# A change to a kernel

A Trainium2 kernel in raw Bass. Each change is traced through the code before it is run; then its result is given, and at the end why.

## The inputs

From the reference program:

~~~python
D_MODEL = 1024
BATCH = 1
SEQ = 512
DEPTH = 2
ATTN_WIDTH = D_MODEL // 2
RNN_WIDTH = D_MODEL - ATTN_WIDTH
DIFF_HEAD_DIM = 64
N_DIFF_HEADS = ATTN_WIDTH // (2 * DIFF_HEAD_DIM)
V_HEAD_DIM = 2 * DIFF_HEAD_DIM
ROT_DIM = DIFF_HEAD_DIM // 4
ROPE_THETA = 500000.0
LRU_BLOCK = 64
N_LRU_BLOCKS = RNN_WIDTH // LRU_BLOCK
CONV_WIDTH = 4
LRU_C = 8.0
D_FF = 4 * D_MODEL
PLE_DIM = 256
Q_BLOCK = 128
EPS = 1e-6
IN_WIDTH = 3 * ATTN_WIDTH + 2 * RNN_WIDTH
GRID_W = 64
CTX_LEN = 256
N_MIXERS = 3
F32 = jnp.float32
M_EXPAND = 2
M_DI = M_EXPAND * D_MODEL
M_HEADDIM = 64
M_NH = M_DI // M_HEADDIM
M_NG = 8
M_HPG = M_NH // M_NG
M_NS = 128
M_CONV_W = 5
M_CHUNK = 128
M_CONV_CH = M_DI + 2 * M_NG * M_NS
M_IN = M_DI + M_CONV_CH + 2 * M_NH
A_HEADDIM = 64
A_NH = D_MODEL // A_HEADDIM
A_NKV = 4
A_REP = A_NH // A_NKV
A_W = A_NH * A_HEADDIM
A_KW = A_NKV * A_HEADDIM
A_IN = 2 * A_W + 2 * A_KW
A_QBLOCK = 128
ROPE_BASE = 10000.0
S_DI = D_MODEL
S_GROUP = 16
S_NG = S_DI // S_GROUP
def setup_inputs(seed=0):
    out = dict(first_inputs(seed))
    for name, value in second_inputs(seed + 1).items():
        if name != "x":
            out[name + "_2"] = value
    return out
def setup_inputs(seed=0):
    import zlib
    import numpy as np
    out = dict(_drawn_inputs(seed))
    spreads = {}
    factors = {'lam_q': 4.287,
     'b_gate_a': 8.0,
     'b_gate_x': 8.0,
     'g_ple': 7.429,
     'ctx_2': 4.517,
     'norm_w_2': 6.307,
     'final_norm_w_2': 23.142,
     'm_conv_b_2': 7.127,
     'm_d_2': 200.0,
     'm_norm_w_2': 8.0,
     'a_q_norm_2': 8.0,
     'a_k_norm_2': 8.0}
    for name, (base, spread) in spreads.items():
        noise = np.random.default_rng([zlib.crc32(name.encode()), seed]).standard_normal(out[name].shape)
        drawn = base * np.exp(spread * noise) if base else spread * noise
        out[name] = jnp.asarray(drawn.astype(out[name].dtype))
    for name, factor in factors.items():
        out[name] = (out[name] * factor).astype(out[name].dtype)
    return out
~~~

## The kernel

This version passes the check below. Parts that the changes do not touch are left out, as marked.

~~~python
import math
from contextlib import ExitStack
import numpy as np
import concourse.bass as bass
from concourse import mybir
F32 = mybir.dt.float32
F32R = mybir.dt.float32r
BF16 = mybir.dt.bfloat16
I32 = mybir.dt.int32
ALU = mybir.AluOpType
ACT = mybir.ActivationFunctionType
AX = mybir.AxisListType
P = 128
DEPTH = 2
D = 1024
KB = D // P
S = 512
TILE = 2048
TM = 256
# ... lines 20 to 32 left out
CTX = 256
T = CTX + S
HALF = T // 2
GROUPS, HPG, HD, NS = 8, 4, 64, 128
MDI = GROUPS * HPG * HD
CHUNK = 128
NC = T // CHUNK
CTX_CHUNKS = CTX // CHUNK
TAPS, CW = 5, T + 2
KVH, REP = 4, 4
QH = KVH * REP
T_LAYERS = DEPTH * LAYER_TILES
# ... lines 45 to 50 stand in the diff
TWO_PI_1, TWO_PI_2 = 6.28125, 0.0019350051879882812
TWO_PI_3 = 2 * math.pi - TWO_PI_1 - TWO_PI_2
MAGIC = 12582912.0
def sbuf_map(nc, top):
    base = 16 * 1024 + 128
    def at(name, kib, shape, dt=F32):
        return nc.alloc_sbuf_tensor_at(name, shape, dt, offset=base + int(kib * 1024))
    return at
class Chain:
    def __init__(self, eng, sem, base=0):
        self.eng, self.sem, self.base, self.n = eng, sem, base, 0
    def __call__(self, ins):
        self.n += 1
        ins.then_inc(self.sem, 1)
        self.eng.wait_ge(self.sem, self.base + self.n)
def build(nc, io, stage=2):
    NT = io["wstream"].shape[0]
    at = sbuf_map(nc, None)
    wraw = at("wraw", 0, [P, 2, TILE])
    whi = at("whi", 16, [P, 2, TILE], F32R)
    wlo = at("wlo", 32, [P, 2, TILE], F32R)
# ... lines 72 to 89 left out
    ident = at("ident", 202, [P, P])
# ... lines 91 to 99 left out
    misc = at("misc", 206.75, [P, 16])
# ... lines 101 to 123 left out
    inhi = at("inhi", 48, [P, KB, T], F32R)
    inlo = at("inlo", 72, [P, KB, T], F32R)
# ... lines 126 to 141 left out
    xte = at("xte", 147.375, [P, NC, 2, HPG, HD])
    wdec = at("wdec", 184.375, [P, HPG, P])
    offs = at("offs", 186.375, [P, 2, HPG, HD])
    stmp = at("stmp", 188.375, [P, HPG, HD])
    acc = at("acc", 189.375, [P, T])
    rs2 = at("rs2", 186.375, [P, T])
    tab = at("tab", 192.375, [P, 10 * NC, 32])
# ... lines 149 to 156 left out
    tabg = at("tabg", 205.5, [P, 10 * NC, HPG])
    cpg = at("cpg", 206.4375, [P, 24])
    mng = at("mng", 206.5625, [P, 2])
    dtw = [at(f"dtw{i}", 174 + 1.5 * i, [P, NC, 64]) for i in range(8)]
# ... lines 161 to 167 stand in the diff
    cosT = at("cosT", 190, [P, S])
    sinT = at("sinT", 192, [P, S])
    rt2 = at("rt2", 194, [P, 2, S])
    bones = at("bones", 198, [P, P])
# ... lines 172 to 190 stand in the diff
    hfin = at("hfin", 120, [P, KB, S])
    hspill = nc.dram_tensor("hspill", (P, KB, T), F32, kind="Internal").ap() if stage > 1 else None
    ps = nc.alloc_psum_tensor("ps", [P, 8, 512], F32)
    TWO = lambda s: ps[:, 2 * s:2 * s + 2, :]
    def sem(name):
        return nc.alloc_semaphore(name)
    wfree, wsplit, tile_done, pool_go, wraw_read = (sem(n) for n in (
        "wfree", "wsplit", "tile_done", "pool_go", "wraw_read"))
    wland = [sem(f"wland{i}") for i in range(2)]
    cst = sem("cst_loaded")
    init_a, init_d = sem("init_a"), sem("init_d")
    layer_go = sem("layer_go")
    lw = [sem(f"layer_weights{i}") for i in range(2)]
# ... lines 204 to 208 left out
    Ls = {n: sem("L_" + n) for n in LN}
    lo_num, hi_num = Ls[LN[0]].num, Ls[LN[-1]].num
    assert hi_num - lo_num == len(LN) - 1
    out_s = sem("out_stored")
    ld2, ldc, spill, ld3, ldm = sem("params2_loaded"), sem("ctx_loaded"), sem("residual_dma"), sem("att_tables"), sem("d_loaded")
    a2, d2 = sem("act_step2"), sem("dve_step2")
    n_sq, n_ss, n_rt, n_rs, n_x = sem("norm_squares"), sem("norm_sums"), sem("norm_root"), sem("norm_rstd"), sem("norm_x")
    in_v = sem("in_scaled")
    in_t, in_hi, in_lo = sem("in_normed"), sem("in_hi"), sem("in_lo")
    dt_p, dt_a, dt_d = sem("dt_pe"), sem("dt_act"), sem("dt_dve")
    blk_ps = sem("block_sums")
    z_t, z_rd, x_rd, o_rd = sem("z_tanh"), sem("z_read"), sem("conv_in_read"), sem("out_read")
    cv_c, cv_t, cv_r, pads = sem("conv_done"), sem("conv_tanh"), sem("conv_silu"), sem("pads_zero")
    pre_ps, tok_r, ck_r, tabg_r = sem("tokens_turned"), sem("tokens_held"), sem("C_held"), sem("group_tables")
    xte_r, st_ps, sc_r, scan_r = sem("x_to_end"), sem("chunk_states"), sem("states_held"), sem("states_scanned")
    la_ps, ex_r, off_ps, offs_r = sem("log_decay"), sem("decay"), sem("off_sums"), sem("off_held")
    W_r, y_ps, y_rd = sem("weights_ready"), sem("y_sums"), sem("y_read")
    uh_r, u_r, sqz_r, acc_r2 = sem("u_hi"), sem("u_ready"), sem("y_squares"), sem("y_squares_added")
# ... lines 227 to 238 stand in the diff
    PREV_B = [SLOT_B[1], None, SLOT_B[3], SLOT_B[4], SLOT_B[5], SLOT_B[0]]
    CREDIT = 2
    def first_tile(l):
        return l * LAYER_TILES
# ... lines 243 to 246 left out
    def _(sp):
        for dst, name in ((h, "x"), (cvec, "cvec"), (lpall, "lparams")):
            sp.dma_start(dst[:, :, :], io[name]).then_inc(cst, 16)
        for dst, a, b in ((ident, 0, 128), (rperm, 128, 256), (misc, 256, 272), (maskf, 272, 400)):
# ... lines 251 to 267 left out
    def _(pool):
        pool.sem_inc(wfree, CREDIT)
        with pool.Fori(0, NT // 2) as i:
            for s in range(2):
                pool.wait_ge(wland[s], i * 16 + 16)
                pool.wait_ge(tile_done, i * 2 + (s + 1))
# ... lines 274 to 277 left out
                for n in range(PIECES):
                    c = slice(n * (TILE // PIECES), (n + 1) * (TILE // PIECES))
                    pool.wait_ge(wraw_read, i * 2 * PIECES + (s * PIECES + n + 1))
                    ins = pool.tensor_tensor(wlo[:, s, c], wraw[:, s, c], whi[:, s, c].bitcast(F32), ALU.subtract)
# ... lines 282 to 289 left out
    def _(pe):
# ... lines 291 to 371 left out
            def rope(m):
                n = rope_n[0]
                rope_n[0] += 1
                pe.wait_ge(L["rope_rd"], n - 1) if n >= 2 else pe.wait_ge(L["gate_t"], 8)
                pe.wait_ge(L["proj_r"], m // 2 + 1)
                pe.matmul(ps[:, 6 + n % 2, :], rperm[:, :], proj[:, m, :], start=True, stop=True
                          ).then_inc(L["rope_ps"], 1)
# ... lines 379 to 390 left out
            def scores(n):
                hd, qb = units[n]
                p, w = n % 2, (qb + 1) * P
                if n < 2:
                    pe.wait_ge(L["v_r"], 2 * n + 2)
                else:
                    pe.wait_ge(L["exp_r"], 2 * (n - 1))
                pe.wait_ge(L["rope_r"], 8)
                for c in range(2):
                    q = proj[64 * c:64 * c + 64, Q0 + hd, qb * P:(qb + 1) * P]
                    pe.matmul(ps[:, 2 * p + c, 0:w], q, proj[64 * c:64 * c + 64, K0 + hd, 0:w], start=True, stop=False)
                    mm = pe.matmul(ps[:, 2 * p + c, qb * P:w], identb[:, :], maskb[:, :], start=False, stop=True)
                mm.then_inc(L["qk_r"], 1)
# ... lines 404 to 486 left out
        def done_wait(k):
            pe.wait_ge(tile_done, k + (1 + CREDIT))
# ... lines 489 to 501 left out
        def dense(s, off, width, src, kbs, last, q, read, kwait=None, parts=(0, 1)):
            hi, lo = src
            if read:
                read()
            N = 3 * len(kbs)
            for group_of in ([parts] if len(parts) == 2 else [[x] for x in parts]):
                n = 0
                for i, kb in enumerate(kbs):
                    if kwait:
                        kwait(kb)
                    c = off(i)
                    for a, b in ((whi, hi), (wlo, hi), (whi, lo)):
                        for half in group_of:
                            mm = pe.matmul(ps[0:width, q + half, 0:HALF], a[:, s, c:c + width],
                                           b[:, kb, half * HALF:(half + 1) * HALF], start=(n == 0), stop=(n == N - 1))
                        n += 1
            if 1 in parts:
                mm.then_inc(tile_done if last else blk_ps, 1)
        IN, U = (inhi, inlo), (uh, ul)
        EIGHT = range(KB)
        def wait_split(k):
            pe.wait_ge(wsplit, k + 1)
# ... lines 524 to 544 left out
        def group(g, last):
# ... lines 546 to 627 left out
            dense(T_G0 % 2, lambda i: i * TM + P, P, IN, EIGHT, True, 2, lambda: pe.wait_ge(z_rd, g * 2 + 1))
# ... lines 629 to 640 left out
            for j in range(KB):
                if j >= 2:
                    read = lambda: pe.wait_ge(o_rd, g * 8 + (8 + j - 1))
                elif last:
# ... lines 645 to 647 left out
                dense((T_G0 + k) % 2, lambda i: i * D + j * P, P, U, range(2), j == KB - 1, 2 - 2 * (j % 2), read)
# ... lines 649 to 652 left out
        pe.wait_ge(y_rd, 6 * GROUPS + 6)
        for half in range(2):
            mm = pe.matmul(ps[:, 6 + half, 0:HALF], ones[:, :], acc[:, half * HALF:(half + 1) * HALF],
                           start=True, stop=True)
# ... lines 657 to 669 stand in the diff
            read()
            q = 2 * (unit % 2)
            order = [(m, kb) for kb in EIGHT for m in range(2)]
            if not kwait:
                order.sort(key=lambda x: x[0])
            for m, kb in order:
                if kwait and m == 0:
                    kwait(kb)
                c = kb * TM + m * P
                for i, (a, b) in enumerate(((whi, hi), (wlo, hi), (whi, lo))):
                    mm = pe.matmul(ps[:, q + m, :], a[:, k % 2, c:c + P], b[:, kb, t0:t0 + S],
# ... lines 681 to 783 stand in the diff
        L = Ls
        A = act.activation
        act.wait_ge(cst, CST)
        A(small[:, 0:16], cvec[:, :, :].rearrange("p a b -> p (a b)"), ACT.Tanh, scale=0.5).then_inc(init_a, 1)
# ... lines 788 to 791 left out
        A(ropeC[:, :], ropeC[:, :], ACT.Sin, scale=-1.0, bias=misc[:, 2:3]).then_inc(init_a, 1)
        act.wait_ge(init_d, INIT_D)
        with act.Fori(0, DEPTH) as l:
            st = Chain(act, L["a_step"])
            def tile_wait(k):
                act.wait_ge(tile_done, l * LAYER_TILES + (k + 1 + CREDIT))
# ... lines 798 to 801 left out
            A(small[:, 8:12], small[:, 4:8], ACT.Exp, scale=-1.0).then_inc(L["lsa"], 1)
            def rounded(j, g):
                for b in (2 * j, 2 * j + 1):
                    A(uhi[:, b, :], h[:, b, :], ACT.Copy, scale=lp[:, g + b:g + b + 1]).then_inc(L["uhi_r"], 1)
            def squared(n, j, tmp):
# ... lines 807 to 810 left out
                A((tmp if j else acc2)[:, :, :], h[:, 2 * j:2 * j + 2, :], ACT.Square).then_inc(L["sq_r"], 1)
# ... lines 812 to 815 left out
            def norm_root(n):
# ... lines 817 to 819 left out
                A(rstd[:, :], ps[:, 4, :], ACT.Sqrt, scale=1.0 / D, bias=misc[:, 0:1]).then_inc(L["sqrt_r"], 1)
# ... lines 821 to 845 left out
            for n in range(8):
                act.wait_ge(L["gate_ps"], n + 1)
                A((ga if n < 4 else gi)[:, n % 4, :], ps[:, 6 + n % 2, :], ACT.Tanh, scale=0.5,
                  bias=small[:, 16 + n:17 + n]).then_inc(L["gate_t"], 1)
# ... lines 850 to 862 left out
            def exps(n):
# ... lines 864 to 867 left out
                for c in range(2):
                    A(pexp[:, p, c, 0:w], ps[:, 2 * p + c, 0:w], ACT.Exp, bias=small[:, 44 + 2 * p + c:45 + 2 * p + c],
                      accum_out=small[:, 48 + 2 * p + c:49 + 2 * p + c]).then_inc(L["exp_r"], 1)
            def head_out(hd):
# ... lines 872 to 925 left out
        def done_wait(k):
            act.wait_ge(tile_done, k + (1 + CREDIT))
        def halves(x):
            return x.rearrange("p (a n) -> p a n", a=2)
        for dst, src in ((p2[:, :], io["params2"]), (triF[:, :], io["consts2"][:, 0:128]),
                         (triB[:, :], io["consts2"][:, 128:256]),
                         (masktmp[:, :, :].rearrange("p a b -> p (a b)"), io["consts2"][:, 256:512]),
                         (drow[:, :], io["m_d"].partition_broadcast(P)),
                         (arow[:, :], io["m_a_log"].partition_broadcast(P))):
# ... lines 935 to 999 left out
        def group(g, last):
            kt = g * G_TILES + T_G0
            blk0 = g * 10 + 2
# ... lines 1003 to 1018 left out
            for c in range(NC):
                act.wait_ge(st_ps, g * 6 + (c + 1))
                q = 4 + (c + 2) % 4
                for slots, d in ((SLOT_F, 0), (SLOT_B, 1)):
                    if c in slots:
                        ins = A(ast[:, slots[c], :], ps[:, q, d * 256:(d + 1) * 256], ACT.Copy)
                ins.then_inc(sc_r, 1)
            def decays(c):
# ... lines 1027 to 1029 left out
                for d in range(2):
                    for r in range(HPG):
                        ins = A(ebuf[:, d, r, :], ps[:, 4 + d, r * P:(r + 1) * P], ACT.Exp,
                                bias=tabg[:, K_NB + 2 * c + d, r:r + 1])
                ins.then_inc(ex_r, 1)
            def u_hi(half):
                act.wait_ge(y_rd, g * 6 + (6 + 3 * half + 3))
                for m in range(2):
                    ins = A(uh[:, m, half * HALF:(half + 1) * HALF], zs[:, m, half * HALF:(half + 1) * HALF],
# ... lines 1039 to 1056 left out
            act.wait_ge(tile_done, kt + CREDIT)
            u_hi(0)
            u_hi(1)
            A(sqz[:, :, :], zs[:, :, :], ACT.Square).then_inc(sqz_r, 1)
# ... lines 1061 to 1070 left out
        root(3, halves(rs2[:, :]), both, 1.0 / MDI)
        act.wait_ge(n_rt, 3)
        for dst, src in ((bones, io["consts2"][:, 512:640]), (perm2, io["consts2"][:, 640:768]),
                         (cosT, io["axial"][0]), (sinT, io["axial"][1])):
            act.dma_start(dst[:, :], src).then_inc(ld3, 16)
        for j in range(4):
            act.wait_ge(n_x, KB + 2 * j + 2)
            A(sq4[:, 2 * j:2 * j + 2, :], oacc[:, 2 * j:2 * j + 2, :], ACT.Square).then_inc(n_sq, 1)
# ... lines 1079 to 1178 stand in the diff
            A(sqb[:, 2 * n:2 * n + 2, 0:S], oacc[:, 2 * n:2 * n + 2, CTX:T], ACT.Square).then_inc(n_sq, 1)
        root(5, rs5[:, :], ps[:, 6, :], 1.0 / D)
    @block.vector
    def _(dve):
        L = Ls
        V = dve
        st = Chain(dve, init_d)
        st(V.memset(ones[:, :], 1.0))
        dve.wait_ge(cst, CST)
        st(V.tensor_copy(identb[:, :], ident[:, :]))
        st(V.tensor_copy(maskb[:, :], maskf[:, :]))
        st(V.tensor_copy(angt[0][:, :], posi[:, :]))
        st(V.tensor_scalar(angt[0][:, :], angt[0][:, :], misc[:, 1:2], None, ALU.mult))
        st(V.tensor_scalar(angt[1][:, :], angt[0][:, :], 1.0 / (2 * math.pi), MAGIC, ALU.mult, ALU.add))
        st(V.tensor_scalar(angt[1][:, :], angt[1][:, :], MAGIC, None, ALU.subtract))
        for part in (TWO_PI_1, TWO_PI_2, TWO_PI_3):
            st(V.scalar_tensor_tensor(out=angt[0][:, :], in0=angt[1][:, :], scalar=-part, in1=angt[0][:, :],
# ... lines 1196 to 1200 left out
        st(V.scalar_tensor_tensor(out=cv, in0=small[:, 0:16], scalar=1.0, in1=cv, op0=ALU.add, op1=ALU.mult))
# ... lines 1202 to 1206 left out
        with dve.Fori(0, DEPTH) as l:
            st = Chain(dve, L["d_step"])
            def tile_wait(k):
                dve.wait_ge(tile_done, l * LAYER_TILES + (k + 1 + CREDIT))
# ... lines 1211 to 1252 left out
            def conv(b):
# ... lines 1254 to 1256 left out
                for i in (1, 2, 3):
                    ins = V.scalar_tensor_tensor(out=xc[:, b, i:], in0=x[:, 0:S - i], scalar=tap(3 - i),
# ... lines 1259 to 1305 left out
            def rope(m, scale):
                n = rope_n[0]
                rope_n[0] += 1
                dve.wait_ge(L["rope_ps"], n + 1)
                V.scalar_tensor_tensor(out=rtmp[:, n % 2, :], in0=ps[:, 6 + n % 2, :], scalar=scale, in1=ropeS[:, :],
                                       op0=ALU.mult, op1=ALU.mult).then_inc(L["rope_rd"], 1)
                st(V.scalar_tensor_tensor(out=proj[:, m, :], in0=proj[:, m, :], scalar=scale, in1=ropeC[:, :],
                                          op0=ALU.mult, op1=ALU.mult))
                dve.wait_ge(L["rope_rd"], n + 1)
                V.tensor_tensor(proj[:, m, :], proj[:, m, :], rtmp[:, n % 2, :], ALU.add).then_inc(L["rope_r"], 1)
# ... lines 1316 to 1403 left out
        def done_wait(k):
            dve.wait_ge(tile_done, k + (1 + CREDIT))
        def halves(x):
            return x.rearrange("p (a n) -> p a n", a=2)
        st = Chain(dve, d2)
# ... lines 1409 to 1459 left out
        dt(V.scalar_tensor_tensor(out=tab[:, K_G:K_G + 2 * NC, :].rearrange("p (c d) r -> p c (d r)", d=2),
                                  in0=dtw[2][:, :, :], scalar=-1.0, in1=arow[:, :].unsqueeze(1).broadcast_to([P, NC, 64]),
                                  op0=ALU.mult, op1=ALU.mult))
# ... lines 1463 to 1512 left out
        def group(g, last):
# ... lines 1514 to 1568 left out
            def u_lo(half):
                dve.wait_ge(uh_r, g * 2 + (half + 1))
                for m in range(2):
                    cols = slice(half * HALF, (half + 1) * HALF)
                    ins = V.scalar_tensor_tensor(out=ul[:, m, cols], in0=zs[:, m, cols], scalar=mng[:, m:m + 1],
# ... lines 1574 to 1609 left out
            def squares(m):
                dve.wait_ge(sqz_r, g + 1)
                ins = V.tensor_tensor(acc[:, :], acc[:, :], sqz[:, m, :], ALU.add)
# ... lines 1613 to 1653 left out
        for b in range(KB):
            st(V.tensor_tensor(oacc[:, b, :], oacc[:, b, :], rs2[:, :], ALU.mult))
            for t0, t1, c in SEG:
                ins = V.scalar_tensor_tensor(out=oacc[:, b, t0:t1], in0=oacc[:, b, t0:t1], scalar=modv[0][:, 16 + b, c:c + 1],
                                             in1=hback[:, b, t0:t1], op0=ALU.mult, op1=ALU.add)
            ins.then_inc(n_x, 1)
        dve.wait_ge(n_x, 2 * KB)
        norm_gain(1)
        recip(4, rs2[:, :])
        make_in(1, oacc)
        dve.wait_ge(rsh_r, 1)
        for m in range(2):
# ... lines 1666 to 1763 stand in the diff
            for m in range(2):
                b = 2 * j + m
                ins = V.scalar_tensor_tensor(out=oacc[:, b, CTX:T], in0=ps[:, 2 * (j % 2) + m, :],
                                             scalar=modv[1][:, 16 + b, 0:1], in1=oacc[:, b, CTX:T],
                                             op0=ALU.mult, op1=ALU.add)
            ins.then_inc(hf_r, 1)
        dve.wait_ge(hf_r, 4)
        recip(5, rs5[:, :])
        for b in range(KB):
            V.scalar_tensor_tensor(out=hfin[:, b, :], in0=oacc[:, b, CTX:T], scalar=p2[:, C2_FN + b:C2_FN + b + 1],
# ... lines 1774 to 1779 left out
def softplus(V, st, out, e, z, z2, p):
    st(V.tensor_scalar(z, e, 2.0, None, ALU.add))
    st(V.reciprocal(z, z))
# ... lines 1783 to 1786 left out
        st(V.scalar_tensor_tensor(out=p, in0=p, scalar=1.0 / n, in1=z2, op0=ALU.add, op1=ALU.mult))
    st(V.scalar_tensor_tensor(out=p, in0=p, scalar=1.0, in1=z, op0=ALU.add, op1=ALU.mult))
# ... lines 1789 to 1803 left out
    for half in (0, 64):
# ... lines 1805 to 1845 left out
def second_tiles(i):
    w, out = i["m_in_w_2"][0], cut_wide(i["m_out_w_2"][0])
    conv0 = MDI
    b0, c0, dt0 = 2 * MDI, 2 * MDI + GROUPS * NS, 2 * MDI + 2 * GROUPS * NS
# ... lines 1850 to 1894 left out
    half = 32
# ... lines 1896 to 1940 left out
~~~

## The check

Each version is built for the chip and then run in the instruction-level simulator with its race detector on. The run must end, and the outputs must be finite and agree with the reference within bounds. A version can fail by a data race, a semaphore race, a deadlock, NaN or inf, wrong values, a read of memory that it has not written, or a refusal by the build. The simulator fills memory that was never written with NaN and refuses most reads of bytes that still belong to an earlier tile.

## Change 1, to the kernel above

~~~diff
--- before.py
+++ after.py
@@ -45,6 +45,7 @@
 T_DT, T_XS0, T_BC0, T_G0 = (T_LAYERS + n for n in range(4))
 G_TILES = 4
 T_ATT = T_G0 + G_TILES * GROUPS - 2
+UNITS = QH * 4
 C2_GF, C2_NW, C2_MB, C2_FN, C2_CP, C2_MN, C2_DTB, C2_QN, C2_KN = 0, 8, 24, 72, 80, 272, 288, 289, 290
 NP2 = 291
 K_G, K_NB, K_EXLA, K_TE, K_DEC = (2 * NC * n for n in range(5))
@@ -161,7 +162,7 @@
     dtT = at("dtT", 171, [64, T])
     qb_ = at("qb", 120, [P, KB, S])
     kf = at("kf", 136, [P, 2, T])
-    vf = at("vf", 142, [P, 2, T])
+    vtok2 = at("vtok2", 142, [P, NC, 256])
     gs = at("gs", 148, [P, KB, S])
     qsq = at("qsq", 164, [P, KB, S])
     ksq = at("ksq", 180, [P, 2, T])
@@ -172,19 +173,16 @@
     perm2 = at("perm2", 198.5, [P, P])
     ohi = at("ohi", 48, [P, KB, S], F32R)
     olo = at("olo", 64, [P, KB, S], F32R)
-    vtok2 = at("vtok2", 80, [P, NC, 256])
-    vaug = at("vaug", 86, [P, NC, P])
-    kk = at("kk", 89, [64, T])
-    nmx = at("nmx", 92, [P, 2, 4, 2])
-    nm4 = at("nm4", 92.125, [P, 2, 4])
-    K1 = [at(f"K1{i}", 164 + 6 * i, [P, T], F32R) for i in range(2)]
-    K2 = [at(f"K2{i}", 167 + 6 * i, [P, T], F32R) for i in range(2)]
-    Q1 = [at(f"Q1{i}", (176, 180, 142)[i], [P, S], F32R) for i in range(3)]
-    Q2 = [at(f"Q2{i}", (178, 182, 144)[i], [P, S], F32R) for i in range(3)]
-    qq = at("qq", 146, [64, S])
-    K2z = [at(f"K2z{i}", (198, 92.5)[i], [P, T], F32R) for i in range(2)]
-    pT2 = at("pT2", 184, [P, NC, S])
-    osum = at("osum", 196, [P, S])
+    pexp2 = [at(f"pexp2{i}", 80 + 3 * i, [P, T]) for i in range(2)]
+    pTu = [at(f"pTu{i}", (86, 89, 92, 189)[i], [P, NC, P]) for i in range(4)]
+    nm = at("nm", 95, [P, 4])
+    rsum = at("rsum", 95.0625, [P, 16])
+    rrec = at("rrec", 95.125, [P, 2, 8])
+    Q1 = [[at(f"Q1{i}{n}", 164 + 6 * i + 2 * n, [P, S], F32R) for n in range(2)] for i in range(2)]
+    QL = [at(f"QL{i}", 168 + 6 * i, [P, S], F32R) for i in range(2)]
+    kk = at("kk", 176, [64, T])
+    K1 = [at(f"K1{i}", (180, 192)[i], [P, T], F32R) for i in range(2)]
+    K2 = [[at(f"K2{i}{n}", (183, 195)[i] + 3 * n, [P, T], F32R) for n in range(2)] for i in range(2)]
     hback = at("hback", 120, [P, KB, T])
     sq4 = at("sq4", 144, [P, KB, T])
     rs5 = at("rs5", 190, [P, S])
@@ -227,12 +225,12 @@
     a_rd, g_t, g_rd, ln_r, rsh_r = sem("kvq_read"), sem("g_tanh"), sem("g_read"), sem("head_log"), sem("head_rstd")
     qn_r, rp_ps, rp_rd, rp_r = sem("qk_normed"), sem("rope2_sums"), sem("rope2_read"), sem("rope2_done")
     ssh, vt_ps, vt_r = sem("head_sums"), sem("v_turned"), sem("v_held")
-    k_hi, k_lo, q_hi, q_lo, va_r = sem("k_hi"), sem("k_lo"), sem("q_hi"), sem("q_lo"), sem("v_of_head")
-    s_ps, mx_r, mx_ps, mxh_r, mxl_r = sem("scores"), sem("max_ready"), sem("max_row"), sem("max_hi"), sem("max_lo")
-    sT_ps, p_r2, o_ps, o_ev, oy2 = sem("scoresT"), sem("probs"), sem("head_out"), sem("head_out_read"), sem("o_gated")
+    k_hi, k_lo, q_hi, q_lo = sem("k_hi"), sem("k_lo"), sem("q_hi"), sem("q_lo")
+    s_ps, mx_r, rs_r, rs_ps = sem("scores"), sem("max_ready"), sem("sum_recips"), sem("sum_rows")
+    tA_ps, tB_ps, tA_r, tB_r = sem("probs_turned_a"), sem("probs_turned_b"), sem("probsT_a"), sem("probsT_b")
+    p_r2, o_ps, o_ev, oy2 = sem("probs"), sem("head_out"), sem("head_out_read"), sem("o_gated")
     oh_r, ol_r, hf_r, fin = sem("o_hi"), sem("o_lo"), sem("final_h"), sem("final_out")
     g_step, h_step = sem("group_step"), sem("heads_step")
-    mxf_r = sem("head_max_ready")
     SLOT_F = {0: 0, 1: 1, 2: 2, 3: 3, 4: 4}
     SLOT_B = {0: 5, 1: 6, 3: 7, 4: 8, 5: 9}
     PREV_F = [None, 0, 1, 2, 3, 4]
@@ -657,13 +655,21 @@
         mm.then_inc(n_ss, 1)
         norm_sums(4, 3, sq4, T)
         pe.wait_ge(o_rd, 8 * GROUPS + 8)
-        for m, k in ((0, 0), (1, 0), (0, 1), (1, 1)):
-            if m == 0:
-                wait_split(T_ATT + k)
-            u = 2 * k + m
-            dense((T_ATT + k) % 2, lambda i: i * TM + m * P, P, IN, EIGHT, m == 1, 2 * m,
-                  (lambda: pe.wait_ge(a_rd, u - 1)) if u >= 2 else None,
-                  (lambda kb: pe.wait_ge(in_lo, KB + kb + 1)) if u == 0 else None)
+        wait_split(T_ATT)
+        for m in range(2):
+            dense(T_ATT % 2, lambda i: i * TM + m * P, P, IN, EIGHT, m == 1, 2 * m, None,
+                  (lambda kb: pe.wait_ge(in_lo, KB + kb + 1)) if m == 0 else None)
+        pe.wait_ge(n_rt, 4)
+        wait_split(T_ATT + 1)
+        for c in range(NC):
+            if c >= 4:
+                pe.wait_ge(vt_r, c - 3)
+            cs = slice(c * P, (c + 1) * P)
+            for kb in EIGHT:
+                for i, (a, w) in enumerate(((inhi, whi), (inhi, wlo), (inlo, whi))):
+                    mm = pe.matmul(ps[:, 4 + c % 4, 0:TM], a[:, kb, cs], w[:, (T_ATT + 1) % 2, kb * TM:(kb + 1) * TM],
+                                   start=(kb == 0 and i == 0), stop=(kb == KB - 1 and i == 2))
+            mm.then_inc(vt_ps if c < NC - 1 else tile_done, 1)
         def lat_tile(k, unit, src, t0, read, kwait=None):
             hi, lo = src
             wait_split(k)
@@ -681,103 +687,116 @@
                                    start=(kb == 0 and i == 0), stop=(kb == KB - 1 and i == 2))
             mm.then_inc(tile_done, 1)
         def q_tile(j):
-            lat_tile(T_ATT + 2 + j, j, IN, CTX, lambda: pe.wait_ge(a_rd, 3 + j))
+            lat_tile(T_ATT + 2 + j, j, IN, CTX, lambda: pe.wait_ge(a_rd, j + 1))
+        def g_tile(j):
+            lat_tile(T_ATT + 6 + j, j, IN, CTX,
+                     lambda: pe.wait_ge(a_rd, 5 + j) if j < 2 else pe.wait_ge(g_rd, j - 1))
         def head_sums_q(b0):
-            pe.wait_ge(a_rd, 4 + b0 // 2 + 2)
-            pe.wait_ge(ln_r, 1 + b0 // 4)
+            pe.wait_ge(a_rd, 2 + b0 // 2 + 2)
+            pe.wait_ge(ln_r, 1) if b0 == 0 else pe.wait_ge(rp_rd, 4)
             for b in range(4):
                 mm = pe.matmul(ps[:, 4 + b, :], bones[:, :], qsq[:, b0 + b, :], start=True, stop=True)
             mm.then_inc(ssh, 1)
+        def rope_turn(n):
+            if n < 4:
+                pe.wait_ge(ln_r, 2)
+            elif n < 8:
+                pe.wait_ge(ln_r, 3)
+            else:
+                pe.wait_ge(rp_rd, n - 3)
+            pe.wait_ge(qn_r, 1 if n < 2 else 2 + (n - 2) // 4)
+            src = kf[:, n, CTX:T] if n < 2 else qb_[:, n - 2, :]
+            pe.matmul(ps[:, 4 + n % 4, :], perm2[:, :], src, start=True, stop=True).then_inc(rp_ps, 1)
         q_tile(0)
         q_tile(1)
+        q_tile(2)
         pe.wait_ge(ld3, 16 * 4)
         pe.wait_ge(a_rd, 2)
-        pe.wait_ge(n_rt, 4)
+        pe.wait_ge(vt_r, NC)
         for m in range(2):
             for half in range(2):
                 mm = pe.matmul(ps[:, 4 + 2 * m + half, 0:HALF], bones[:, :], ksq[:, m, half * HALF:(half + 1) * HALF],
                                start=True, stop=True)
         mm.then_inc(ssh, 1)
-        q_tile(2)
+        q_tile(3)
         head_sums_q(0)
-        q_tile(3)
+        g_tile(0)
+        for n in range(4):
+            rope_turn(n)
+        g_tile(1)
         head_sums_q(4)
-        for j in range(4):
-            lat_tile(T_ATT + 6 + j, j, IN, CTX,
-                     lambda: pe.wait_ge(a_rd, 7 + j) if j < 2 else pe.wait_ge(g_rd, j - 1))
-        pe.wait_ge(ln_r, 3)
-        for n in range(10):
-            pe.wait_ge(qn_r, 1 if n < 2 else 2 + (n - 2) // 4)
-            if n >= 4:
-                pe.wait_ge(rp_rd, n - 3)
-            src = kf[:, n, CTX:T] if n < 2 else qb_[:, n - 2, :]
-            pe.matmul(ps[:, 4 + n % 4, :], perm2[:, :], src, start=True, stop=True).then_inc(rp_ps, 1)
-        pe.wait_ge(g_rd, 4)
-        for c in range(NC):
-            if c >= 4:
-                pe.wait_ge(vt_r, c - 3)
-            for b in range(2):
-                mm = pe.transpose(ps[:, c % 4, b * P:(b + 1) * P], vf[:, b, c * P:(c + 1) * P], ident[:, :])
-            mm.then_inc(vt_ps, 1)
-        pe.wait_ge(vt_r, NC)
-        pe.wait_ge(rp_rd, 10)
-        def score_max(h, t):
-            j, p = h // REP % 2, h % 3
-            if t == 0:
-                if h % REP == 0:
-                    pe.wait_ge(k_lo, h // REP + 1)
-                pe.wait_ge(q_lo, h + 1)
-            q = 2 * (t % 2)
-            n = 4 * h + t
-            if n >= 2:
-                pe.wait_ge(mx_r, n - 1)
-            for half in range(2):
-                ks = slice(half * HALF, (half + 1) * HALF)
-                pe.matmul(ps[:, q + half, 0:HALF], Q1[p][:, t * P:(t + 1) * P], K1[j][:, ks],
-                          start=True, stop=False)
-                mm = pe.matmul(ps[:, q + half, 0:HALF], Q2[p][:, t * P:(t + 1) * P], K2z[j][:, ks],
-                               start=False, stop=True)
+        g_tile(2)
+        for n in range(4, 8):
+            rope_turn(n)
+        g_tile(3)
+        for n in range(8, 10):
+            rope_turn(n)
+        def scores(u):
+            b, t, e = u // 8, u // 2 % 4, u % 2
+            j, p = b // 2 % 2, b % 2
+            if u == 0:
+                pe.wait_ge(g_rd, 4)
+            if u % 8 == 0:
+                pe.wait_ge(q_lo, b + 1)
+                pe.wait_ge(k_lo, b // 2 + 1)
+            if u >= 2:
+                pe.wait_ge(p_r2, u - 1)
+            ts = slice(t * P, (t + 1) * P)
+            for q, k0, k1 in ((0, 0, S), (1, S, T)):
+                out = ps[:, 2 * e + q, 0:k1 - k0]
+                pe.matmul(out, Q1[p][e][:, ts], K1[j][:, k0:k1], start=True, stop=False)
+                mm = pe.matmul(out, QL[p][:, ts], K2[j][e][:, k0:k1], start=False, stop=True)
             mm.then_inc(s_ps, 1)
-        def max_row(h):
-            pe.wait_ge(mxf_r, h + 1)
-            if h:
-                pe.wait_ge(mxl_r, h)
+        def turn_probs(u):
+            pe.wait_ge(p_r2, u + 1)
+            if u == 0:
+                pe.wait_ge(rp_rd, 10)
+            else:
+                pe.wait_ge(tA_r, u)
+            for kb in range(4):
+                mm = pe.transpose(ps[:, 4, kb * P:(kb + 1) * P], pexp2[u % 2][:, kb * P:(kb + 1) * P], ident[:, :])
+            mm.then_inc(tA_ps, 1)
+            if u:
+                pe.wait_ge(tB_r, u)
+            for kb in range(4, NC):
+                mm = pe.transpose(ps[:, 5, (kb - 4) * P:(kb - 3) * P], pexp2[u % 2][:, kb * P:(kb + 1) * P], ident[:, :])
+            mm.then_inc(tB_ps, 1)
+        def attend(u):
+            b, t, j = u // 8, u // 2 % 4, u // 16
+            pe.wait_ge(tA_r, u + 1)
+            pe.wait_ge(tB_r, u + 1)
+            if t == 0 and b:
+                pe.wait_ge(o_ev, b)
+            for kb in range(NC):
+                for e in range(2):
+                    mm = pe.matmul(ps[64 * e:64 * e + 64, 6, t * P:(t + 1) * P], vtok2[:, kb, HD * j:HD * j + HD],
+                                   pTu[(u - 1 + e) % 4][:, kb, :], start=(kb == 0), stop=(kb == NC - 1))
+            mm.then_inc(o_ps, 1)
+        def sum_rows(b):
+            pe.wait_ge(rs_r, b + 1)
+            if b:
+                pe.wait_ge(oy2, b)
             for t in range(4):
-                mm = pe.matmul(ps[:, 4, t * P:(t + 1) * P], nm4[:, h % 2, t:t + 1].broadcast_to([P, P]), ident[:, :],
-                               start=True, stop=True)
-            mm.then_inc(mx_ps, 1)
-        def attend(h):
-            j, p = h // REP, h % 3
-            pe.wait_ge(mxl_r, h + 1)
-            def pv(kb):
-                pe.wait_ge(p_r2, 6 * h + kb + 1)
-                if kb == 0:
-                    pe.wait_ge(va_r, j + 1)
-                    if h:
-                        pe.wait_ge(o_ev, h)
-                return pe.matmul(ps[:, 7, :], vaug[:, kb, :], pT2[:, kb, :], start=(kb == 0), stop=(kb == NC - 1))
-            for kb in range(NC):
-                n = 6 * h + kb
-                if n >= 2:
-                    pe.wait_ge(p_r2, n - 1)
-                pe.matmul(ps[:, 5 + kb % 2, :], K1[j % 2][:, kb * P:(kb + 1) * P], Q1[p][:, :], start=True, stop=False)
-                pe.matmul(ps[:, 5 + kb % 2, :], K2[j % 2][:, kb * P:(kb + 1) * P], Q2[p][:, :], start=False, stop=True
-                          ).then_inc(sT_ps, 1)
-                if h + 1 < QH and kb < 4:
-                    score_max(h + 1, kb)
-                if kb == NC - 1 and h + 1 < QH:
-                    max_row(h + 1)
-                if kb:
-                    pv(kb - 1)
-            pv(NC - 1).then_inc(o_ps, 1)
-        for t in range(4):
-            score_max(0, t)
-        max_row(0)
-        for h in range(QH):
-            attend(h)
+                for e in range(2):
+                    n = 2 * t + e
+                    mm = pe.matmul(ps[64 * e:64 * e + 64, 7, t * P:(t + 1) * P],
+                                   rrec[:, b % 2, n:n + 1].broadcast_to([P, HD]), ident[:, :], start=True, stop=True)
+            mm.then_inc(rs_ps, 1)
+        scores(0)
+        scores(1)
+        for u in range(UNITS):
+            turn_probs(u)
+            if u + 2 < UNITS:
+                scores(u + 2)
+            if u % 2 == 0 and u:
+                attend(u - 1)
+            if u % 8 == 1 and u > 8:
+                sum_rows(u // 8 - 1)
+        attend(UNITS - 1)
+        sum_rows(QH // 2 - 1)
         for j in range(4):
             lat_tile(T_ATT + 10 + j, j, (ohi, olo), 0, (lambda: pe.wait_ge(hf_r, j - 1)) if j >= 2 else (
-                lambda: pe.wait_ge(mx_r, 64)), (lambda kb: pe.wait_ge(ol_r, kb + 1)) if j == 0 else None)
+                lambda: pe.wait_ge(p_r2, UNITS)), (lambda kb: pe.wait_ge(ol_r, kb + 1)) if j == 0 else None)
         norm_sums(5, 4, sqb, S)
     @block.scalar
     def _(act):
@@ -1079,100 +1098,101 @@
         root(4, halves(rs2[:, :]), both, 1.0 / D)
         make_in(1)
         blk0 = 2 + 10 * (GROUPS - 1) + 8
-        for n in range(4):
-            k, m = n // 2, n % 2
-            act.wait_ge(blk_ps, blk0 + k + 1) if m == 0 else done_wait(T_ATT + k)
+        for m in range(2):
+            act.wait_ge(blk_ps, blk0 + 1) if m == 0 else done_wait(T_ATT)
             src = ps[:, 2 * m:2 * m + 2, 0:HALF]
-            ins = A(halves((vf if k else kf)[:, m, :]), src, ACT.Copy)
-            if k == 0:
-                ins = A(halves(ksq[:, m, :]), src, ACT.Square)
-            ins.then_inc(a_rd, 1)
+            A(halves(kf[:, m, :]), src, ACT.Copy)
+            A(halves(ksq[:, m, :]), src, ACT.Square).then_inc(a_rd, 1)
+        for c in range(NC):
+            act.wait_ge(vt_ps, c + 1) if c < NC - 1 else done_wait(T_ATT + 1)
+            A(vtok2[:, c, :], ps[:, 4 + c % 4, 0:TM], ACT.Copy).then_inc(vt_r, 1)
         def q_tile(j):
             done_wait(T_ATT + 2 + j)
             A(qb_[:, 2 * j:2 * j + 2, :], TWO(j % 2), ACT.Copy)
             A(qsq[:, 2 * j:2 * j + 2, :], TWO(j % 2), ACT.Square).then_inc(a_rd, 1)
+        def g_tanh(j):
+            done_wait(T_ATT + 6 + j)
+            A(gs[:, 2 * j:2 * j + 2, :], TWO(j % 2), ACT.Tanh, scale=0.5).then_inc(g_t, 1)
+        def q_log(n):
+            act.wait_ge(ssh, 2 + n)
+            A(qsq[:, 4 * n:4 * n + 4, :], ps[:, 4:8, :], ACT.Ln, scale=1.0 / HD, bias=misc[:, 0:1]).then_inc(ln_r, 1)
+            act.wait_ge(ln_r, 2 + n)
+        def q_root(n):
+            A(qsq[:, 4 * n:4 * n + 4, :], qsq[:, 4 * n:4 * n + 4, :], ACT.Exp, scale=-0.5).then_inc(rsh_r, 1)
+        def split_q(b, part):
+            if part == 0:
+                act.wait_ge(rp_r, b + 3)
+                if b >= 2:
+                    act.wait_ge(s_ps, 8 * b - 8)
+            e, half = part // 2, part % 2
+            ins = A(Q1[b % 2][e][64 * half:64 * half + 64, :], qb_[64 * e:64 * e + 64, b, :], ACT.Copy)
+            if part == 3:
+                ins.then_inc(q_hi, 1)
+        def split_k(j, part):
+            src = kf[64 * (j % 2):64 * (j % 2) + 64, j // 2, :]
+            if part == 0:
+                act.wait_ge(rp_r, j // 2 + 1)
+                if j:
+                    act.wait_ge(k_lo, j)
+                if j >= 2:
+                    act.wait_ge(s_ps, 16 * j - 16)
+                A(kk[:, :], src, ACT.Copy)
+            elif part == 1:
+                A(K1[j % 2][0:64, :], src, ACT.Copy)
+            elif part == 2:
+                A(K2[j % 2][0][0:64, :], src, ACT.Copy)
+            else:
+                A(K2[j % 2][1][64:128, :], src, ACT.Copy).then_inc(k_hi, 1)
         q_tile(0)
         q_tile(1)
+        q_tile(2)
         act.wait_ge(ssh, 1)
         k4 = ksq[:, :, :].rearrange("p m (a n) -> p (m a) n", a=2)
         A(k4, ps[:, 4:8, 0:HALF], ACT.Ln, scale=1.0 / HD, bias=misc[:, 0:1]).then_inc(ln_r, 1)
-        q_tile(2)
         q_tile(3)
-        for n in range(2):
-            act.wait_ge(ssh, 2 + n)
-            A(qsq[:, 4 * n:4 * n + 4, :], ps[:, 4:8, :], ACT.Ln, scale=1.0 / HD, bias=misc[:, 0:1]).then_inc(ln_r, 1)
-        act.wait_ge(ln_r, 3)
+        q_log(0)
         A(ksq[:, :, :], ksq[:, :, :], ACT.Exp, scale=-0.5).then_inc(rsh_r, 1)
-        for n in range(2):
-            A(qsq[:, 4 * n:4 * n + 4, :], qsq[:, 4 * n:4 * n + 4, :], ACT.Exp, scale=-0.5).then_inc(rsh_r, 1)
-        for j in range(4):
-            done_wait(T_ATT + 6 + j)
-            A(gs[:, 2 * j:2 * j + 2, :], TWO(j % 2), ACT.Tanh, scale=0.5).then_inc(g_t, 1)
-        for c in range(NC):
-            act.wait_ge(vt_ps, c + 1)
-            A(vtok2[:, c, :], ps[:, c % 4, 0:256], ACT.Copy).then_inc(vt_r, 1)
-        act.wait_ge(rp_r, 10)
-        act.wait_ge(vt_r, NC)
-        def split_q(hq, part):
-            r0 = 64 * (hq % 2)
-            src = qb_[r0:r0 + 64, hq // 2, :]
-            if part == 0:
-                if hq:
-                    act.wait_ge(q_lo, hq)
-                if hq > 2:
-                    act.wait_ge(o_ps, hq - 2)
-                A(qq[:, :], src, ACT.Copy)
-            elif part == 1:
-                A(Q1[hq % 3][0:64, :], src, ACT.Copy)
-            else:
-                A(Q1[hq % 3][64:128, :], src, ACT.Copy).then_inc(q_hi, 1)
-        def max_hi(hq):
-            act.wait_ge(mx_ps, hq + 1)
-            A(Q2[hq % 3][64:128, :], ps[64:128, 4, :], ACT.Copy).then_inc(mxh_r, 1)
-        def ones_and_v(j):
-            if j:
-                act.wait_ge(o_ps, 4 * j)
-            A(vaug[:, :, 0:64], vtok2[:, :, 64 * j:64 * j + 64], ACT.Copy).then_inc(va_r, 1)
+        q_root(0)
+        g_tanh(0)
+        g_tanh(1)
+        q_log(1)
+        q_root(1)
+        g_tanh(2)
+        act.wait_ge(qn_r, 3)
+        for part in range(4):
+            split_q(0, part)
+        for part in range(4):
+            split_k(0, part)
+        g_tanh(3)
+        def probs(u):
+            p = u % 2
+            act.wait_ge(mx_r, u + 1)
+            if u >= 2:
+                act.wait_ge(tB_ps, u - 1)
+            n = u // 8 % 2 * 8 + u % 8
+            A(pexp2[p][:, :], ps[:, 2 * p:2 * p + 2, :].rearrange("p a n -> p (a n)")[:, 0:T], ACT.Exp,
+              bias=nm[:, u % 4:u % 4 + 1], accum_out=rsum[:, n:n + 1]).then_inc(p_r2, 1)
         def o_hi(b):
             act.wait_ge(oy2, b + 1)
             A(ohi[:, b, :], qb_[:, b, :], ACT.Copy).then_inc(oh_r, 1)
-        def split_k(j):
-            src = kf[64 * (j % 2):64 * (j % 2) + 64, j // 2, :]
-            if j:
-                act.wait_ge(k_lo, j)
-            if j >= 2:
-                act.wait_ge(o_ps, 4 * (j - 1))
-            A(kk[:, :], src, ACT.Copy)
-            A(K1[j % 2][0:64, :], src, ACT.Copy)
-            A(K2[j % 2][0:64, :], src, ACT.Copy)
-            A(K2z[j % 2][0:64, :], src, ACT.Copy).then_inc(k_hi, 1)
-        for part in range(3):
-            split_q(0, part)
-        split_k(0)
-        ones_and_v(0)
-        for part in range(3):
-            split_q(1, part)
-        max_hi(0)
-        for hq in range(QH):
-            if hq:
-                act.wait_ge(o_ps, hq)
-            for kb in range(NC):
-                act.wait_ge(sT_ps, 6 * hq + kb + 1)
-                A(pT2[:, kb, :], ps[:, 5 + kb % 2, :], ACT.Exp).then_inc(p_r2, 1)
-                if kb < 3 and hq + 2 < QH:
-                    split_q(hq + 2, kb)
-            if hq + 1 < QH:
-                max_hi(hq + 1)
-            if hq % REP == 1 and hq // REP + 1 < KVH:
-                split_k(hq // REP + 1)
-            if hq % 2 == 0 and hq:
-                o_hi(hq // 2 - 1)
-            act.wait_ge(o_ps, hq + 1)
-            r0 = 64 * (hq % 2)
-            A(qb_[r0:r0 + 64, hq // 2, :], ps[0:64, 7, :], ACT.Copy)
-            A(osum[r0:r0 + 64, :], ps[64:128, 7, :], ACT.Copy).then_inc(o_ev, 1)
-            if hq % REP == REP - 1 and hq // REP + 1 < KVH:
-                ones_and_v(hq // REP + 1)
+        probs(0)
+        probs(1)
+        for u in range(UNITS):
+            b, i = u // 8, u % 8
+            act.wait_ge(tA_ps, u + 1)
+            if u >= 4:
+                act.wait_ge(o_ps, u // 2 - 1)
+            if u == 3:
+                act.wait_ge(rp_r, 10)
+            A(pTu[u % 4][:, 0:4, :], ps[:, 4, :].rearrange("p (k n) -> p k n", k=4), ACT.Copy).then_inc(tA_r, 1)
+            if u + 2 < UNITS:
+                probs(u + 2)
+            if i < 4 and b + 1 < QH // 2:
+                split_q(b + 1, i)
+            if i >= 4 and b % 2 == 0 and b // 2 + 1 < KVH:
+                split_k(b // 2 + 1, i - 4)
+            if i == 4 and b:
+                o_hi(b - 1)
         o_hi(QH // 2 - 1)
         for n in range(4):
             act.wait_ge(hf_r, n + 1)
@@ -1666,98 +1686,116 @@
             ins = V.scalar_tensor_tensor(out=kf[:, m, :], in0=kf[:, m, :], scalar=p2[:, C2_KN:C2_KN + 1],
                                          in1=ksq[:, m, :], op0=ALU.mult, op1=ALU.mult)
         ins.then_inc(qn_r, 1)
-        for n in range(2):
+        dve.wait_ge(qn_r, 1)
+        st(V.memset(K2[0][0][64:128, :].bitcast(F32), 0.0))
+        st(V.memset(K2[0][1][0:64, :].bitcast(F32), 0.0))
+        def q_norm(n):
             dve.wait_ge(rsh_r, 2 + n)
             V.scalar_tensor_tensor(out=qb_[:, 4 * n:4 * n + 4, :], in0=qb_[:, 4 * n:4 * n + 4, :],
                                    scalar=p2[:, C2_QN:C2_QN + 1], in1=qsq[:, 4 * n:4 * n + 4, :],
                                    op0=ALU.mult, op1=ALU.mult).then_inc(qn_r, 1)
-        dve.wait_ge(qn_r, 3)
-        for x in K2:
-            st(V.memset(x[64:128, :].bitcast(F32), 0.0))
-            st(V.memset(x[64:65, :].bitcast(F32), 1.0))
-            st(V.memset(x[96:97, :].bitcast(F32), 1.0))
-        for j in range(4):
+        def gate(j):
             dve.wait_ge(g_t, j + 1)
             x = gs[:, 2 * j:2 * j + 2, :]
             V.scalar_tensor_tensor(out=x, in0=x, scalar=1.0, in1=TWO(j % 2), op0=ALU.add, op1=ALU.mult
                                    ).then_inc(g_rd, 1)
-        for n in range(10):
-            x, f = (kf[:, n, CTX:T], 1.0) if n < 2 else (qb_[:, n - 2, :], HD ** -0.5)
+        def rope_of(n):
+            return (kf[:, n, CTX:T], 1.0) if n < 2 else (qb_[:, n - 2, :], HD ** -0.5)
+        def rope_sin(n):
             dve.wait_ge(rp_ps, n + 1)
-            V.scalar_tensor_tensor(out=rt2[:, n % 2, :], in0=ps[:, 4 + n % 4, :], scalar=f, in1=sinT[:, :],
+            if n >= 2:
+                dve.wait_ge(rp_r, n - 1)
+            V.scalar_tensor_tensor(out=rt2[:, n % 2, :], in0=ps[:, 4 + n % 4, :], scalar=rope_of(n)[1], in1=sinT[:, :],
                                    op0=ALU.mult, op1=ALU.mult).then_inc(rp_rd, 1)
+        def rope_add(n):
+            x, f = rope_of(n)
             st(V.scalar_tensor_tensor(out=x, in0=x, scalar=f, in1=cosT[:, :], op0=ALU.mult, op1=ALU.mult))
             dve.wait_ge(rp_rd, n + 1)
             V.tensor_tensor(x, x, rt2[:, n % 2, :], ALU.add).then_inc(rp_r, 1)
-            if n >= 1:
-                dve.wait_ge(rp_r, n)
-        dve.wait_ge(rp_r, 10)
-        dve.wait_ge(vt_r, NC)
-        st(V.memset(vaug[:, :, 64:128], 1.0))
-        for x in Q2:
-            st(V.memset(x[64:128, :].bitcast(F32), 0.0))
-        for x in K2z:
-            st(V.memset(x[64:128, :].bitcast(F32), 0.0))
+        def rope(n):
+            rope_sin(n)
+            rope_add(n)
         k = Chain(dve, h_step)
         def k_split(j):
             dve.wait_ge(k_hi, j + 1)
             V.tensor_tensor(K1[j % 2][64:128, :], kk[:, :], K1[j % 2][0:64, :].bitcast(F32), ALU.subtract
                             ).then_inc(k_lo, 1)
-        def q_split(hq):
-            p = hq % 3
-            dve.wait_ge(q_hi, hq + 1)
-            V.tensor_tensor(Q2[p][0:64, :], qq[:, :], Q1[p][0:64, :].bitcast(F32), ALU.subtract).then_inc(q_lo, 1)
-        def sum_recip(b, t):
-            dve.wait_ge(o_ev, 2 * b + 2)
-            k(V.reciprocal(osum[:, t * P:(t + 1) * P], osum[:, t * P:(t + 1) * P]))
-        def maxima(hq, b=None):
-            p = hq % 2
-            if hq > 1:
-                dve.wait_ge(mx_ps, hq - 1)
-            for t in range(4):
-                dve.wait_ge(s_ps, 4 * hq + t + 1)
-                q = 2 * (t % 2)
-                V.tensor_reduce(nmx[:, p, t, :], ps[:, q:q + 2, 0:HALF], AX.X, ALU.max).then_inc(mx_r, 1)
-                if b is not None and t < 3:
-                    sum_recip(b, t)
-            dve.wait_ge(mx_r, 4 * hq + 4)
-            V.tensor_reduce(nm4[:, p, :], nmx[:, p, :, :], AX.X, ALU.max, negate=True).then_inc(mxf_r, 1)
-            dve.wait_ge(mxf_r, hq + 1)
+        def q_split(b):
+            p = b % 2
+            dve.wait_ge(q_hi, b + 1)
+            for e in range(2):
+                r = slice(64 * e, 64 * e + 64)
+                ins = V.tensor_tensor(QL[p][r, :], qb_[r, b, :], Q1[p][e][r, :].bitcast(F32), ALU.subtract)
+            ins.then_inc(q_lo, 1)
+        q_norm(0)
+        rope(0)
+        rope(1)
+        gate(0)
+        rope(2)
+        rope(3)
+        gate(1)
+        q_norm(1)
+        rope(4)
+        rope(5)
+        gate(2)
+        rope(6)
+        rope(7)
+        q_split(0)
+        k_split(0)
+        gate(3)
+        rope_sin(8)
+        rope_sin(9)
+        def maximum(u):
+            p = u % 2
+            dve.wait_ge(s_ps, u + 1)
+            V.tensor_reduce(nm[:, u % 4:u % 4 + 1], ps[:, 2 * p:2 * p + 2, :].rearrange("p a n -> p (a n)")[:, 0:T],
+                            AX.X, ALU.max, negate=True).then_inc(mx_r, 1)
+        def recips(b):
+            dve.wait_ge(p_r2, 8 * b + 8)
+            n = b % 2 * 8
+            V.reciprocal(rrec[:, b % 2, :], rsum[:, n:n + 8]).then_inc(rs_r, 1)
         def gated(b):
-            x, g = qb_[:, b, :], gs[:, b, :]
-            k(V.tensor_tensor(x, x, osum[:, :], ALU.mult))
-            V.scalar_tensor_tensor(out=x, in0=x, scalar=0.5, in1=g, op0=ALU.mult, op1=ALU.mult).then_inc(oy2, 1)
+            dve.wait_ge(o_ps, 4 * b + 4)
+            V.scalar_tensor_tensor(out=qb_[:, b, :], in0=ps[:, 6, :], scalar=0.5, in1=gs[:, b, :],
+                                   op0=ALU.mult, op1=ALU.mult).then_inc(o_ev, 1)
+        def normed(b):
+            dve.wait_ge(rs_ps, b + 1)
+            dve.wait_ge(o_ev, b + 1)
+            V.tensor_tensor(qb_[:, b, :], qb_[:, b, :], ps[:, 7, :], ALU.mult).then_inc(oy2, 1)
         def o_lo(b):
             dve.wait_ge(oh_r, b + 1)
             V.tensor_tensor(olo[:, b, :], qb_[:, b, :], ohi[:, b, :].bitcast(F32), ALU.subtract).then_inc(ol_r, 1)
-        def max_lo(hq):
-            p = hq % 3
-            dve.wait_ge(mxh_r, hq + 1)
-            V.tensor_tensor(Q2[p][96:128, :], ps[96:128, 4, :], Q2[p][96:128, :].bitcast(F32), ALU.subtract
-                            ).then_inc(mxl_r, 1)
-        q_split(0)
-        k_split(0)
-        q_split(1)
-        maxima(0)
-        max_lo(0)
-        for hq in range(QH):
-            pair = hq // 2 - 1 if hq % 2 == 0 and hq else None
-            if hq + 1 < QH:
-                maxima(hq + 1, pair)
-            if hq + 2 < QH:
-                q_split(hq + 2)
-            if hq + 1 < QH:
-                max_lo(hq + 1)
-            if hq % REP == 1 and hq // REP + 1 < KVH:
-                k_split(hq // REP + 1)
-            if pair is not None:
-                sum_recip(pair, 3)
-                gated(pair)
-            if hq % 2 == 1 and hq > 1:
-                o_lo(hq // 2 - 1)
-        for t in range(4):
-            sum_recip(QH // 2 - 1, t)
+        maximum(0)
+        rope_add(8)
+        maximum(1)
+        rope_add(9)
+        dve.wait_ge(rp_r, 10)
+        for u in range(UNITS):
+            b, i = u // 8, u % 8
+            dve.wait_ge(tB_ps, u + 1)
+            if u >= 4:
+                dve.wait_ge(o_ps, u // 2 - 1)
+            V.tensor_copy(pTu[u % 4][:, 4:NC, :], ps[:, 5, 0:2 * P].rearrange("p (k n) -> p k n", k=2)).then_inc(tB_r, 1)
+            if u + 2 < UNITS:
+                maximum(u + 2)
+            if b and i == 0:
+                recips(b - 1)
+            if b and i == 1:
+                gated(b - 1)
+            if b and i == 2:
+                normed(b - 1)
+            if u == 3:
+                k(V.memset(K2[1][0][64:128, :].bitcast(F32), 0.0))
+                k(V.memset(K2[1][1][0:64, :].bitcast(F32), 0.0))
+            if i == 3 and b % 2 == 1 and b // 2 + 1 < KVH:
+                k_split(b // 2 + 1)
+            if i == 4 and b + 1 < QH // 2:
+                q_split(b + 1)
+            if b and i == 6:
+                o_lo(b - 1)
+        recips(QH // 2 - 1)
         gated(QH // 2 - 1)
+        normed(QH // 2 - 1)
         o_lo(QH // 2 - 1)
         for j in range(4):
             done_wait(T_ATT + 10 + j)
~~~

### Trace

1. The hunks, in order.
   - `UNITS = QH * 4` = 64.
   - SBUF: `vf` goes and `vtok2` moves to 142. `pexp2`, `pTu`, `nm`, `rsum`, `rrec`, `Q1`, `QL`, `kk`, `K1`, `K2` are laid out anew.
   - Semaphores: `va_r`, `mx_ps`, `mxh_r`, `mxl_r`, `sT_ps`, `mxf_r` go; `rs_r`, `rs_ps`, `tA_ps`, `tB_ps`, `tA_r`, `tB_r` come.
   - PE: V is computed directly per token chunk in banks 4-7; q/g tiles interleave with rope; attention becomes `scores`, `turn_probs`, `attend`, `sum_rows`.
   - ACT: copies, logs, splits, `probs`, half of the turned copies.
   - DVE: norms, rope, gates, `maximum`, other half of the copies, `recips`, `gated`, `normed`.

2. SBUF in KiB.
   - `pexp2` 80-86, `pTu` 86-95 and 189-192, `nm`/`rsum`/`rrec` 95-95.1875: all but the fourth `pTu` lie in `inlo` (72-96).
   - `Q1`/`QL` 164-176 and `kk` 176-179 lie in `qsq` (164-180).
   - `K1[0]` 180-183 and `K2[0]` 183-189 cover `ksq` (180-186).
   - `K1[1]` 192-195 and `K2[1]` 195-201 cover `sinT`, `rt2`, `bones`, `perm2`. `ident` begins at 202, so nothing live is hit statically. Each overlap needs an order.

3. Does anything write `inlo` too early? The last reader is `g_tile(3)`. `nm` is written after `s_ps`, whose matmul follows `g_tile(3)`; the Trainium skill (TensorE) says matmuls complete in program order. `probs` waits `mx_r`, and the `pTu` copies wait on the transposes. Closed.

4. V tile. PE waits `n_rt` 4 before banks 4-7. Chunk c=4 waits `vt_r` 1, c=5 waits 2. `vt_ps` reaches 5, and c=5 increments `tile_done`, which ACT meets with `done_wait(T_ATT + 1)`. Moving columns `kb*TM:(kb+1)*TM` hold both m halves, so `vtok2[:, c, 0:256]` is the four V heads in order. Its bytes at 142-148 overlap `hback` and `sq4`; the `hback` reads precede the norm whose `n_rt` 4 PE waits for, and the `sq4` sums end before it. `blk_ps` now counts one here, and ACT waits only `blk0 + 1`. Closed.

5. Banks 0-3 over tiles. `q_tile(0)` waits `a_rd` 1, `q_tile(2)` 3, `q_tile(3)` 4; `g_tile(0)` 5, `g_tile(1)` 6 (total 2+4=6); `g_tile(2)` waits `g_rd` 1, `g_tile(3)` 2. Each matches the previous user of that pair.

6. Banks 4-7. K sums wait `vt_r` 6; `head_sums_q(0)` waits `ln_r` 1; rope 0-3 wait `ln_r` 2; `head_sums_q(4)` waits `rp_rd` 4; rope 4-7 wait `ln_r` 3; rope 8 waits `rp_rd` 5, rope 9 waits 6. Is there a cycle? DVE goes rope 0,1, `gate(0)`, rope 2,3, where `g_t` 1 needs only `g_tile(0)`, issued before the ropes. `q_norm(1)` needs `rsh_r` 3, which ACT produces after `g_tanh(1)` and `ssh` 3. `rope(6)` needs `qn_r` 3, given just before. `q_split(0)` needs ACT's copies, waiting `rp_r` 3. None waits on a later self.

7. `rt2`: `rope_sin(8)` and `rope_sin(9)` run before the adds. They use different slots, and `rope_sin(9)` waits `rp_r` 8, the reader of slot 1. Closed.

8. Early zeroing: `memset(K2[0][0][64:128])` overwrites `ksq`. DVE's own gain is the last reader and `dve.wait_ge(qn_r, 1)` precedes. `K2[0][1]` covers old `rs2`, consumed before the in-splits. `Q1[0]` waits `qn_r` 3, after both `qsq` reads. `K2[1]` is zeroed at u=3, after `rp_r` 10; ACT writes `K1[1]` at u=5, after its `rp_r` 10 at u=3. `pTu[3]` over `cosT` has the same waits on both writers. Closed.

9. Score algebra: `Q1[p][e]` holds hi in both halves against `K1` (hi, lo); `QL` holds lo of head e in half e against `K2[e]`, hi in that half and zero in the other. All halves have writers: the parts of `split_q` and `split_k`, DVE's `q_split` and `k_split`, plus memsets. The dropped term is lo times lo.

10. Unit loop.
   - `scores(u)` fills banks 2e, 2e+1 after `p_r2` u-1, so unit u-2 was read. `nm[u%4]` reuse is covered by that.
   - `probs(u)` waits `mx_r` u+1 and `tB_ps` u-1, freeing `pexp2[u%2]`.
   - `turn_probs(0)` waits `rp_rd` 10; later ones wait `tA_r` u for bank 4 and `tB_r` u for bank 5. ACT reads only 4, DVE only 5.
   - `pTu[u%4]` at u=4 waits `o_ps` 1, that is `attend(1)`, issued at PE trip 2; u=63 waits 30, and unit 59 is in attend number 30. Right.

11. Is interleaving e=0 and e=1 accumulation in bank 6 a fault, with `start` twice in one bank? The Trainium skill (PSUM) limits the clearing to written 32-partition quadrants: 0-63 and 64-127 are disjoint. A later t clears only bits, and earlier columns keep data. Output start 64 with 64 columns is an allowed column tile. Closed.

12. Pair tail at b=1: DVE `recips(0)` at u=8 waits `p_r2` 8; PE `attend(7)` at u=8; `gated(0)` at u=9 waits `o_ps` 4; `sum_rows(0)` at PE u=9 waits `rs_r` 1, already past; `normed(0)` at u=10 waits `rs_ps` 1; `attend(9)` at PE u=10 waits `o_ev` 1. ACT `o_hi(0)` at u=12, `o_lo(0)` at u=14. No cycle. `rsum` index (b%2)*8 + 2t+e equals `n = 2*t + e` in `rrec`. Reusing `rsum` at b+2 follows `maximum`, later on DVE than `recips`.

13. Next operands: `split_q(b+1)` waits `s_ps` 8b, the end of block b-1. `q_split(b+1)` at i=4 precedes `scores(8b+8)` at PE trip 8b+6. `split_k(1)` at u=4-7, `k_split(1)` at u=11, needed by `scores(16)` at trip 14. For j=2, `s_ps` 16 is the right count.

14. End: `attend(63)` makes `o_ps` 32; `recips(7)` waits `p_r2` 64; `sum_rows(7)` waits `oy2` 7; the out tiles wait `p_r2` 64 and `ol_r`. Bank 6 for the last norm follows `gated(7)` through `ol_r`. Counts agree.

15. Forecast: no fault found. The riskiest new access is the fourth `pTu` over `cosT`, closed by `if u == 3: act.wait_ge(rp_r, 10)` and DVE's own wait. The remaining doubt is the left-out lines on the norms and the other SBUF names. A pass is expected.

Verdict before the run: it passes the check (chance of passing: 86 in 100).

### Result

The version passed the check. It also gave the right result on a Trainium2 chip.

## Why change 1 passed

A near version failed with a data race:

~~~text
RaceCondition: Single-core race (core 0)
WRITE(K200_188) without proper synchronization with prior op READ(ksq_162) which is DVE instruction #1523, but this WRITE is only synchronized with DVE instructions through #1521.
[cut]
~~~

From that version to this one:

~~~diff
--- before.py
+++ after.py
@@ -1687,4 +1687,5 @@
                                          in1=ksq[:, m, :], op0=ALU.mult, op1=ALU.mult)
         ins.then_inc(qn_r, 1)
+        dve.wait_ge(qn_r, 1)
         st(V.memset(K2[0][0][64:128, :].bitcast(F32), 0.0))
         st(V.memset(K2[0][1][0:64, :].bitcast(F32), 0.0))
~~~

The version holds because each new SBUF name that reuses bytes is written after the last reader of the old name. The closest call printed here is on the Vector queue. `K2[0][0]` starts at 183 and takes 3 KiB; `ksq` (`[P, 2, T]` at 180) ends at 186, so `K2[0][0]` lies on `ksq[:, 1, :]`. The gain loop for `kf` reads `ksq[:, m, :]`, and the next compute instruction is `st(V.memset(K2[0][0][64:128, :].bitcast(F32), 0.0))`. `st` waits only after its own instruction, so it gives the first memset no wait beforehand. The line that does is `dve.wait_ge(qn_r, 1)`, met when the last gain instruction completes.

The near version lacked just that line. Its message names WRITE(K200) against READ(ksq), DVE instruction #1523, with the write synchronized only through #1521; the reader is likely the m=1 gain. The rule comes from the message: a compute write on the same engine as an earlier compute reader still needs a wait that covers that reader, or an explicit drain. The Trainium skill's VectorE page shows the related read-after-write hazard between consecutive DVE instructions, not this write-after-read one. In the kernel before the change, `dve.wait_ge(qn_r, 3)` stood before the `K2` memsets, which then lay over `qsq`.

The trace in hindsight. The deciding step is 8: it saw that `memset(K2[0][0][64:128])` overwrites `ksq` and closed it with `dve.wait_ge(qn_r, 1)`, the exact line the near version lacks. The counts in steps 4 to 7 and 10 to 14 recompute to the printed waits. Step 15 ranked the fourth `pTu` over `cosT` as riskiest; the near run points at `K2[0][0]` instead. Step 8's words on `rs2`, step 4's on the `hback` and `sq4` readers and step 14's on the last norm's bank rest on left-out lines; the pass settles these for the checker, and the right chip result agrees.

To carry over. When a change lays a new SBUF tensor over an old one and clears it on the engine that last read the old one, look for a wait on that reader's increment before the first clear; a helper that waits only after each instruction does not supply it.
